# A change to a kernel

A Trainium2 kernel in raw Bass. Each change is traced through the code before it is run; then its result is given, and at the end why.

## The inputs

From the reference program:

~~~python
D_MODEL = 1024
BATCH = 1
SEQ = 512
DEPTH = 1
GRID_W = 64
CTX_LEN = 256
MIX_WIDTH = D_MODEL
HG_WIDTH = MIX_WIDTH // 2
HG_HEADS = 4
HG_KDIM = 128
HG_KEYS = HG_HEADS * HG_KDIM
HG_VDIM = HG_WIDTH // HG_HEADS
SC_WIDTH = MIX_WIDTH - HG_WIDTH
CONV_W = 3
CHUNK = 32
N_EXPERTS = 16
EC_CAPACITY = 2
EXPERT_DFF = 2 * D_MODEL
N_MOD = 6
EPS = 1e-6
IN_COLS = 3 * HG_KEYS + 2 * HG_WIDTH + 3 * SC_WIDTH
PLE_DIM = 256
NSA_HEADS = 8
NSA_GROUPS = 2
NSA_HPG = NSA_HEADS // NSA_GROUPS
HEAD_DIM = 64
CMP_LEN = 32
CMP_STRIDE = 16
CMP_HIDDEN = 256
SEL_LEN = 64
SEL_TOP = 16
WINDOW = 512
Q_BLOCK = 128
FORCE_SCORE = 1e4
CONV_CH = 512
CONV_WIDTH = 31
D_FF = 2816
FFN_CONV_WIDTH = 3
NEG = -1e30
NSA_Q = NSA_HEADS * HEAD_DIM
NSA_KV = 3 * 2 * NSA_GROUPS * HEAD_DIM
NSA_GATE = 3 * NSA_HEADS
CONV_IN = 2 * CONV_CH
MERGE = 2 * D_MODEL
N_IN = NSA_Q + NSA_KV + NSA_GATE + CONV_IN + MERGE
_drawn_inputs = setup_inputs
def setup_inputs(seed=0):
    out = dict(first_inputs(seed))
    for name, value in second_inputs(seed + 1).items():
        if name != "x":
            out[name + "_2"] = value
    return out
def setup_inputs(seed=0):
    import zlib
    import numpy as np
    out = dict(_drawn_inputs(seed))
    spreads = {}
    factors = {'ctx': 7.592,
     'c_ctx': 8.0,
     'norm_mix': 4.583,
     'norm_ffn': 7.118,
     'hg_norm': 8.0,
     'g_mix_2': 2.791,
     'cmp_pos_k_2': 24.063,
     'cmp_pos_v_2': 22.939,
     'conv_b_2': 4.027,
     'conv_ln_g_2': 2.899,
     'conv_ln_b_2': 8.0,
     'b_conv_out_2': 4.956,
     'ffn_conv_b_2': 4.112,
     'g_ple_2': 27.463}
    for name, (base, spread) in spreads.items():
        noise = np.random.default_rng([zlib.crc32(name.encode()), seed]).standard_normal(out[name].shape)
        drawn = base * np.exp(spread * noise) if base else spread * noise
        out[name] = jnp.asarray(drawn.astype(out[name].dtype))
    for name, factor in factors.items():
        out[name] = (out[name] * factor).astype(out[name].dtype)
    return out
~~~

## The kernel

This version passes the check below. Parts that the changes do not touch are left out, as marked.

~~~python
from contextlib import ExitStack
import concourse.bass as bass
from concourse import mybir
F32 = mybir.dt.float32
F32R = mybir.dt.float32r
I32 = mybir.dt.int32
ALU = mybir.AluOpType
ACT = mybir.ActivationFunctionType
AX = mybir.AxisListType
P = 128
T = 512
D = 1024
SLOT = 4096
# ... lines 14 to 20 stand in the diff
    "pe_up", "pe_down", "pe_comb", "pe_sq", "pe_z", "pe_cmp", "pe_att", "pe_val", "pe_mrg", "pe_ffn", "pe_ple", "pe_fin",
# ... lines 22 to 33 left out
def build_program(nc, I, out):
    ctx = ExitStack()
    with ctx:
        s = {n: ctx.enter_context(nc.semaphore("s_" + n)) for n in DMA_SEMS + SEMS}
        at, bank_of, count = {}, {}, {}
        def up(ins, name, *key):
            ins.then_inc(s[name], 1)
            count[name] = at[(name, *key)] = at[name] = count.get(name, 0) + 1
        def so_far(name):
            return count.get(name, 0)
        def val(name, *key):
            return at.get((name, *key) if key else name, 1) if counting else at[(name, *key) if key else name]
        NW = 53200
        M = 24832
# ... lines 48 to 57 left out
        def mem(n, at_=None):
            if at_ is None:
                at_ = cursor[0]
                cursor[0] += n
            assert at_ + n <= NW, (at_, n)
            assert at_ + n <= M or at_ >= M
            return low[:, at_:at_ + n] if at_ < M else high[:, at_ - M:at_ - M + n]
# ... lines 65 to 68 left out
        def own(n, at_):
            if (at_, n) not in full:
                full[at_, n] = lay(f"f_{at_}_{n}", at_, n, F32)
            return full[at_, n][:, :]
        def v3(ap, a):
            return ap.rearrange("p (a b) -> p a b", a=a)
        def flat(ap):
            return ap.rearrange("p a b -> p (a b)")
        slot_at = [SLOT * i for i in range(4)]
        cursor[0] = 4 * SLOT
        ident = mem(128)
        onesD = mem(128)
        onesC = mem(128)
        ones256 = mem(256)
        epst = mem(1)
# ... lines 84 to 92 left out
        small = mem(600)
# ... lines 94 to 97 left out
        XT_AT = cursor[0]
        mem(8 * T)
        XT = v3(own(8 * T, XT_AT), 8)
# ... lines 101 to 126 left out
        MH, ML = v3(memR(2048, M + 14336), 4), v3(memR(2048, M + 4096), 4)
# ... lines 128 to 149 stand in the diff
        lbm, lb0, lb1 = small[:, 24:32], small[:, 32:40], small[:, 40:48]
        top = small[0:16, 144:208]
        U2H, U2L = v3(memR(4096, M), 8), v3(memR(4096, M + 4096), 8)
        r1, rr, rstd2 = mem(512, M + 23136), mem(512, M + 23648), mem(512, M + 19584)
        gain12, rtok, brow = small[:, 560:568], small[:, 568:572], small[:, 576:592]
        q2 = v3(mem(2048, M + 8192), 4)
        KZ = mem(2048, M + 10240).rearrange("p (b g t) -> p b g t", b=2, g=2)
        VS = mem(1024, M + 12288).rearrange("p (b t n) -> p b t n", b=2, t=4)
        GT = v3(mem(96, M + 13312), 4)
        kcat = [v3(mem(1024, M + 13440 + 1024 * i), 2) for i in range(2)]
        CO = v3(own(2048, M + 15488), 4)
        CI = v3(mem(2048, M + 17536), 4)
        RB = [mem(992, M + 21120 + 992 * i).rearrange("p (m g n) -> p m g n", m=16, g=2) for i in range(2)]
        pcs = [mem(256, M + 26752 + 256 * i) for i in range(2)]
        ct = [mem(512, M + 24704 + 512 * i) for i in range(3)]
# ... lines 165 to 171 left out
        st = [small[:, 144 + 24 * i:168 + 24 * i] for i in range(2)]
# ... lines 173 to 186 left out
        ptok = v3(mem(4 * 256, M + 26240), 4)
# ... lines 188 to 193 left out
        col, fill_at, rows0, rows1 = {}, [0] * 5, [], []
# ... lines 195 to 223 left out
        def cols(w, c0, n):
            def parts(slot):
# ... lines 226 to 231 stand in the diff
                return [(dst, w[r0:r0 + nk * P, :].rearrange("(k p) n -> p k n", p=P))]
            return parts
        win, win2, wup = I["w_in"][0], I["w_in_2"][0], I["w_up_2"][0]
        def qparts(slot):
            dst = slot.rearrange("p (k i g c) -> p k i g c", k=8, i=4, g=2)
# ... lines 237 to 245 left out
            def parts(slot):
                v = slot.rearrange("p (k n) -> p k n", k=8)
                return [(v[:, :, 256 * h:256 * h + 256],
                         wup[:, 2816 * h + 256 * c:2816 * h + 256 * c + 256].rearrange("(k p) n -> p k n", p=P))
                        for h in range(2)]
            return parts
        def downparts(h, k0, nk):
            def parts(slot):
                return [(slot[:, 0:512 * nk].rearrange("p (k n) -> p k n", k=nk),
                         I["w_down_2"][0][128 * k0:128 * (k0 + nk), 512 * h:512 * h + 512]
                         .rearrange("(k p) n -> p k n", p=P))]
# ... lines 257 to 260 left out
        chunks = [(cols(win, c0, 512), 4096, True) for c0 in (512, 1536, 1024, 0, 2048, 3072)]
        chunks += [(cols(win, c0, 512), 4096, True) for c0 in (3584, 2560)]
# ... lines 263 to 269 stand in the diff
                   (rows(I["w_conv_out_2"][0], 0, 4), 4096, True), (cols(win2, 3352, 512), 4096, True),
                   (cols(win2, 3864, 512), 4096, True), (cols(I["w_out_2"][0], 0, 512), 4096, True),
                   (cols(I["w_out_2"][0], 512, 512), 4096, True)]
        CG, CV, KV, KVG, Q2, CK1, WO2, GA1, CO2, GB1, WO3 = (N1 + i for i in (0, 1, 2, 3, 4, 5, 7, 8, 10, 11, 13))
# ... lines 274 to 283 left out
        nth = {c: i for i, c in enumerate(divided)}
        pair = [c % 2 for c in range(N1)] + [c % 2 for c in range(NC_ - N1)]
        landed, n_dma = [], [0, 0]
        for c in range(NC_):
            n_dma[pair[c]] += 16 * len(chunks[c][0](own(SLOT, slot_at[2 * pair[c]])))
            landed.append(n_dma[pair[c]])
        def whole(c):
            return own(SLOT, slot_at[2 * pair[c]])
        def high_part(c):
# ... lines 293 to 295 left out
        def quarter(c, i):
            step = chunks[c][1] // 4
# ... lines 298 to 304 stand in the diff
        def v_divide(v, c, pieces=(1, 3)):
            for i in pieces:
                z = quarter(c, i)
                v.wait_ge(s["hi"], val("hi", c, i))
                up(v.tensor_tensor(low_part(c)[:, z], whole(c)[:, z], high_part(c)[:, z].bitcast(F32), ALU.subtract),
                   "lo_v", c, i)
        def g_divide(g, c, pieces=(0, 2)):
            for i in pieces:
                z = quarter(c, i)
                g.wait_ge(s["hi"], val("hi", c, i))
                up(g.tensor_tensor(low_part(c)[:, z], whole(c)[:, z], high_part(c)[:, z].bitcast(F32), ALU.subtract),
                   "lo_g", c, i)
# ... lines 317 to 326 left out
        off = [0, 128, 384, 768]
        offk = [0, 512, 896, 1152]
        def sync(sp):
            def load_chunk(c):
                for dst, src in chunks[c][0](whole(c)):
                    sp.dma_start(dst, src).then_inc(s[f"w{pair[c]}"], 16)
            for i in range(2):
                sp.dma_start(xtok[:, 2 * i:2 * i + 2, :], x_v[:, 2 * i:2 * i + 2, :]).then_inc(s[f"x{i}"], 16)
            sp.wait_ge(s["stage0"], 1)
            for dst, src in rows0:
                sp.dma_start(dst, src).then_inc(s["rows0"], 16)
            for c in range(4):
                for dst, src in cols(I["w_ada"][0], 512 * c, 512)(early[c]):
                    sp.dma_start(dst, src).then_inc(s[f"ada{c}"], 16)
            load_chunk(0)
            sp.dma_start(ctok, I["ctx"][0].rearrange("(t p) d -> p t d", p=P)).then_inc(s["ctx"], 16)
            sp.wait_ge(s["pe_ada"], val("pe_ada", 1))
            load_chunk(1)
            def ada_pieces(n0, n1):
                for n in range(n0, n1):
# ... lines 347 to 354 left out
                    else:
                        sp.wait_ge(s["pe_proj"], val("pe_proj", "cgate", 1, 1))
# ... lines 357 to 359 left out
            for c in range(2, N1 - 1):
                sp.wait_ge(s[freed(c - 2)[0]], val(*freed(c - 2)))
# ... lines 362 to 385 stand in the diff
                    src = I["w_up" if r > 15 else "w_gate"][0, e][128 * part:128 * part + 128, :]
# ... lines 387 to 396 stand in the diff
                if c == UP:
                    sp.wait_ge(s["pe_sq"], val("pe_sq", 3, 7, 0))
                    sp.wait_ge(s["u2l_v"], val("u2l_v", 3, 6))
                    sp.wait_ge(s["u2h"], val("u2h", 3, 7))
                    sp.dma_start(ptok, I["p_2"][0, 0].rearrange("(t p) d -> p t d", p=P)).then_inc(s["ptok"], 16)
# ... lines 402 to 407 left out
        def moe_used(q):
            p, r = divmod(q, 24)
            return ("pe_down", p, r - 16) if r >= 16 else ("pe_up", p, r // 8, r % 8)
# ... lines 411 to 426 left out
        def tensor(pe):
# ... lines 428 to 432 left out
            def take(key, *reader):
                b = turn["order"][turn["i"] % len(turn["order"])]
                turn["i"] += 1
                after(b)
                free[b], bank_of[key] = reader, b
                return banks[b]
            def claim(b, key, *reader):
                after(b)
                free[b], bank_of[key] = reader, b
                return banks[b]
            def hold(key, *reader):
                o = take(key, *reader)
                turn["order"] = [x_ for x_ in turn["order"] if x_ != bank_of[key]]
                return o
            def let_go(key):
                i_ = turn["i"] % len(turn["order"])
                turn["order"] = turn["order"][i_:] + turn["order"][:i_] + [bank_of[key]]
                turn["i"] = 0
            def weights(c, k, nk):
                q = ((k + 1) * 4 - 1) // nk
                for i in (q - 1, q):
                    if i >= 0 and (c, i) not in ready:
                        ready.add((c, i))
                        name = "lo_v" if i % 2 else "lo_g"
                        pe.wait_ge(s[name], val(name, c, i))
            def three(o, wh, wl, xh, xl, first, last):
                pe.matmul(o, wh, xh, start=first, stop=False)
                pe.matmul(o, wl, xh, start=False, stop=False)
                return pe.matmul(o, wh, xl, start=False, stop=last)
            def tiles(c, nk):
                n = chunks[c][1] // nk
                return (z[:, 0:nk * n].rearrange("p (k n) -> p k n", k=nk) for z in (high_part(c), low_part(c)))
            def turn_blocks(o, blocks):
                for n, b in enumerate(blocks):
                    k, m = b.shape[0], b.shape[1]
                    ins = pe.transpose(o[:, m * n:m * n + m] if k == P else o[:, k * n:k * n + k], b, ident[0:k, 0:k])
                return ins
# ... lines 470 to 667 left out
            def square_sum(g, d, key, first, last_, which=0):
                pe.wait_ge(s["sq"], val("sq", g, d, which))
                sq_ = (sq1, sq2, sq3, sq4, sq4)[g - 1][sq_turn[g]]
                sq_turn[g] ^= 1
                up(pe.matmul(banks[bank_of[key]][:, :], onesD, sq_, start=first, stop=last_), "pe_sq", g, d, which)
# ... lines 673 to 732 left out
            def gather(p, k):
                i = p % 2
                o = take(("xs", p, k), "v_gather", "xs", p, k)[:, 0:128]
                pe.wait_ge(s["v_gather"], val("v_gather", "sp", p))
# ... lines 737 to 740 left out
            def gates(p):
# ... lines 742 to 756 stand in the diff
# ... lines 757 to 773 left out
            for p in range(8):
# ... lines 775 to 797 left out
                for kc in range(8):
                    ws = [v3(expert_weights(48 * p + 32 + 2 * kc + e), 2) for e in range(2)]
                    pe.wait_ge(s["hT"], val("hT", p, kc // 2))
                    for k in range(2):
                        for f in range(2):
                            for e in range(2):
                                ins = pe.matmul(o[f][64 * e:64 * e + 64, :], hT[:, 2 * kc + k, 64 * e:64 * e + 64],
# ... lines 805 to 829 stand in the diff
                for k in range(8):
# ... lines 831 to 835 left out
                    for j in range(4):
                        z = slice(128 * j, 128 * j + 128)
# ... lines 838 to 849 stand in the diff
                    ins = three(o[0:m, :], wh[:, k, c0:c0 + m], wl[:, k, c0:c0 + m], U2H[:, k, :], U2L[:, k, :], k == 0, k == 7)
# ... lines 851 to 867 stand in the diff
            columns(KVG, 256, 24, 2)
# ... lines 869 to 875 stand in the diff
                w = v3(whole(c), 16)
                o = take(("cm", w_), "a_cmp", "hid", w_)
                pe.wait_ge(s[f"w{pair[c]}"], landed[c])
                pe.wait_ge(s["v_z"], val("v_z", "rb", w_))
# ... lines 880 to 926 left out
            def values(un):
# ... lines 928 to 938 left out
                for kt in range(4):
                    n = min(kt, 2)
                    reader = "turned_v" if n == 1 else "turned_a"
                    for g in range(2):
                        pe.wait_ge(s[reader], val(reader, un, g, n))
                        ins = pe.matmul(banks[ob][64 * g:64 * g + 64, 128 * kt:512], VS[:, br, kt, 64 * g:64 * g + 64],
# ... lines 945 to 952 stand in the diff
# ... lines 953 to 1082 left out
        def scalar(a):
            def bank(*key):
                return banks[bank_of[key]] if key in bank_of else banks[0]
            def copy(o, i):
                return a.activation(o, i, ACT.Copy)
# ... lines 1088 to 1271 left out
            for p in range(8):
# ... lines 1273 to 1277 left out
                if p:
                    a.wait_ge(s["pe_down"], val("pe_down", p - 1, 7))
# ... lines 1280 to 1282 left out
                a.wait_ge(s["pe_down"], val("pe_down", p, 7))
                if p:
# ... lines 1285 to 1336 stand in the diff
                    ins = a.activation(HID[:, h, :, 0:31], v3(bank("cm", w_)[:, 64 * h:64 * h + 62], 2), ACT.Gelu_apprx_tanh)
# ... lines 1338 to 1492 left out
        def vector(v):
            def bank(*key):
                return banks[bank_of[key]] if key in bank_of else banks[0]
# ... lines 1496 to 1501 stand in the diff
            v.wait_ge(s["pe_pre"], val("pe_pre", "pt"))
# ... lines 1503 to 1515 left out
                up(v.tensor_copy(XT[:, 4:8, 128 * t:128 * t + 128], v3(bank("xt", t, 1)[:, :], 4)), "v_pre", "xt", t, 1)
# ... lines 1517 to 1594 left out
                up(v.tensor_tensor(gE, gE, K, ALU.mult), "v_gla", "ek", d)
# ... lines 1596 to 1642 left out
            def gla(d):
# ... lines 1644 to 1651 left out
                own_wait("v_gla")
                for t in range(4):
                    v.wait_ge(s["pe_scores"], val("pe_scores", d, t))
# ... lines 1655 to 1660 stand in the diff
                        prev = Sring[:, (i - 1) % 7, :, :] if i else S0[:, d, :, :]
# ... lines 1662 to 1671 left out
                                                         op1=ALU.add)
# ... lines 1673 to 1685 stand in the diff
            up(v.tensor_tensor(adaT[:, 16:48, :], bank("adaR")[:, 0:64].rearrange("p (t r) -> p t r", r=2),
                               col["b_ada"][:, 16:48].unsqueeze(2).to_broadcast([P, 32, 2]), ALU.add), "adaT", "rest")
            gla(0)
# ... lines 1689 to 1697 stand in the diff
# ... lines 1698 to 1733 left out
            up(v.tensor_copy(sums, bank("st", 1)[0:64, :]), "v_route", "lg")
# ... lines 1735 to 1768 left out
            own_wait("v_route")
            v.wait_ge(s["pe_route"], val("pe_route", "place"))
            up(v.tensor_tensor(flat(slotT), flat(slotT), bank("place")[:, 0:64], ALU.mult), "v_route", "slotT")
# ... lines 1772 to 1778 stand in the diff
                if p > 1:
                    v.wait_ge(s["pe_gather"], val("pe_gather", "sgT", p - 2))
                else:
# ... lines 1782 to 1790 stand in the diff
                    v.wait_ge(s["pe_up"], val("pe_up", p - 2, 1, 7))
                for k in ks:
                    v.wait_ge(s["pe_gather"], val("pe_gather", "xs", p, k))
                    up(v.tensor_scalar(xsT[p % 2][:, k, :], bank("xs", p, k)[:, 0:128],
                                       mod[:, 2, k:k + 1], adaT[:, 24 + k, 0:1], ALU.mult, ALU.add), "v_gather", "xs", p, k)
            def gates(p):
                v.wait_ge(s["pe_gather"], val("pe_gather", "sgT", p))
# ... lines 1798 to 1816 stand in the diff
# ... lines 1817 to 1821 left out
                for fc in range(4):
                    v.wait_ge(s["a_up"], val("a_up", p, fc))
                    o = ab[:, 512 * fc:512 * fc + 512].rearrange("a (c k p) -> a c p k", c=2, k=2)
                    up(v.tensor_tensor(o, bank("up", p, 1, fc).rearrange("a (c p k) -> a c p k", c=2, k=2),
# ... lines 1826 to 1841 stand in the diff
                    v.wait_ge(s[name], val(name, gen, d - 2))
                f = FTS[gen][d % 2]
                up(v.scalar_tensor_tensor(out=f, in0=XT[:, d, :], scalar=gain[:, d:d + 1], in1=r_, op0=ALU.mult, op1=ALU.mult),
                   "v_norm", gen, d)
# ... lines 1846 to 1864 stand in the diff
                if j == 1:
                    v_divide(v, KV)
            own_wait("v_z")
            up(v.reciprocal(r1, r1), "v_z", "r1")
            own_wait("v_z")
            up(v.tensor_tensor(rstd2, rr, r1, ALU.mult), "v_z", "rstd2")
# ... lines 1871 to 1886 left out
# ... lines 1887 to 1906 stand in the diff
# ... lines 1907 to 1927 left out
            def weights(un, g):
                su, ri = st[un % 2][:, 8:16], st[un % 2][:, 16:24]
                v.wait_ge(s["a_att"], val("a_att", "s", un, g, 3))
                up(v.reciprocal(ri[:, 4 * g:4 * g + 4], su[:, 4 * g:4 * g + 4]), "v_att", "ri", un, g)
# ... lines 1932 to 2092 left out
                up(v.tensor_tensor(XT[:, d, :], XT[:, d, :], fg[d % 2], ALU.add), "xt", "pg", d)
# ... lines 2094 to 2101 left out
        def gpsimd(g):
# ... lines 2103 to 2147 left out
            ):
                g.dma_start(dst, src).then_inc(s["small"], 16)
            g_divide(g, ZF)
# ... lines 2151 to 2172 stand in the diff
                i, br = un // 2, un % 2
# ... lines 2174 to 2211 left out
            for d in range(8):
                if d in (0, 4):
# ... lines 2214 to 2220 stand in the diff
            program(Dry())
# ... lines 2222 to 2249 left out
~~~

## The check

Each version is built for the chip and then run in the instruction-level simulator with its race detector on. The run must end, and the outputs must be finite and agree with the reference within bounds. A version can fail by a data race, a semaphore race, a deadlock, NaN or inf, wrong values, a read of memory that it has not written, or a refusal by the build. The simulator fills memory that was never written with NaN and refuses most reads of bytes that still belong to an earlier tile. The race detector takes semaphore waits and drains, with what follows from them, as order. Queue order serves between TensorE's matmuls and transposes, except in the row-tile case below; on another engine it does not order a compute instruction's write after an earlier compute instruction's read, whatever the distance. It also counts as data races, when nothing orders them, two engines on one PSUM bank and 32-partition quadrant, reads included; two matmuls from different row tiles of one tiling mode into one bank and quadrant; and two Pool instructions in which different Q7 cores both read or both write the same 16 partitions, the cores being counted from each operand's start partition. A wait on an engine's compute instruction covers its earlier compute instructions. Most reads of SBUF or PSUM bytes last written under another tensor's name are refused, padding included.

## Change 1, to the kernel above

~~~diff
--- before.py
+++ after.py
@@ -14,7 +14,7 @@
 EPS = 1e-6
 NEG = -1e30
 DMA_SEMS = (*(f"g{i}" for i in range(6)), "x0", "x1", "rows0", "rows", "small", "ctx", "ada0", "ada1", "ada2", "ada3", "w0", "w1", "ptok", "out",
-            *(f"m{i}" for i in range(12)))
+            *(f"m{i}" for i in range(14)))
 SEMS = (
     "hi", "lo_v", "lo_g", "pe_gla",
     "pe_pre", "pe_ada", "pe_proj", "pe_scores", "pe_scan", "pe_inter", "pe_fill", "pe_mix", "pe_route", "pe_gather",
@@ -128,22 +128,25 @@
         osb, osq = gE, v3(mem(2048, M + 2048), 4)
         sq1 = [mem(512, M + 8192), mem(512, M + 8704)]
         sums = mem(512, M + 9216)[0:64, :]
-        WRm = v3(mem(256, M + 16384), 8)
+        WRm = v3(mem(256, M + 2048), 8)
         wk = [mem(512, M + 9728 + 512 * i)[0:16, :] for i in range(2)]
         ones_row = mem(512, M + 10752)[0:16, :]
-        aff = v3(mem(64, M + 17408), 4)
-        slotT = v3(mem(64, M + 17472), 4)
+        aff = v3(mem(64, M + 15872), 4)
+        slotT = v3(mem(64, M + 15936), 4)
         H2 = v3(mem(4096, M), 4)
         xsT = [v3(mem(1024, M + 4096 + 1024 * i), 8) for i in range(2)]
         Sp = [v3(mem(512, M + 6144 + 512 * i), 4) for i in range(2)]
-        Sg = [v3(mem(512, M + 7168 + 512 * i), 4) for i in range(2)]
-        SgT = [mem(512, M + 8192 + 512 * i) for i in range(2)]
-        ab = mem(2048, M + 9216)
-        hT = v3(mem(2048, M + 11264), 16)
-        moe_slot = [own(2048, 2048 * i if i < 8 else M + 17536 + 2048 * (i - 8)) for i in range(12)]
-        ys = mem(1024, M + 13312)
-        stm = v3(mem(2048, M + 14336), 4)
-        sq2 = [mem(512, M + 16384), mem(512, M + 16896)]
+        Sg = v3(mem(512, M + 7168), 4)
+        SgT = [mem(512, M + 7680 + 512 * i) for i in range(2)]
+        ab = mem(2048, M + 8704)
+        hT = v3(mem(2048, M + 10752), 16)
+        NSLOT = 14
+        moe_slot = [own(2048, 2048 * (i - 6) if i > 5 else M + 16000 + 2048 * ((i + 3) % 6)) for i in range(NSLOT)]
+        ys = mem(1024, M + 12800)
+        stm = v3(mem(2048, M + 13824), 4)
+        sq2 = [mem(512, M + 24704), mem(512, M + 25216)]
+        roots = mem(512, M + 26752)[0:64, :]
+        eps12, nfw = small[0:64, 594:595], small[:, 528:536]
         ss, dec = small[:, 48:54], small[:, 54:118].rearrange("p (h n) -> p h n", h=4)
         last, ssq, red = small[:, 118:122], small[:, 122:138], small[:, 138:142]
         lb, oml, noml = small[:, 0:8], small[:, 8:16], small[:, 16:24]
@@ -226,6 +229,11 @@
                 dst = slot[:, 0:8 * n].rearrange("p (k n) -> p k n", k=8)
                 return [(dst, w[:, c0:c0 + n].rearrange("(k p) n -> p k n", p=P))]
             return parts
+        def quartered(parts):
+            def four_parts(slot):
+                (dst, src), = parts(slot)
+                return [(dst[:, 2 * i:2 * i + 2, :], src[:, 2 * i:2 * i + 2, :]) for i in range(4)]
+            return four_parts
         def rows(w, r0, nk):
             def parts(slot):
                 dst = slot[:, 0:nk * D].rearrange("p (k n) -> p k n", k=nk)
@@ -263,7 +271,7 @@
         chunks += [(cols(I["w_out"][0], 512 * h, 512), 4096, True) for h in range(2)]
         ZF, VI, ZB, QC, GC, GATEC, VC_, GATEB, WO = range(9)
         N1 = len(chunks)
-        chunks += [(cols(win2, 1816, 512), 4096, True), (cols(win2, 1304, 512), 4096, True),
+        chunks += [(quartered(cols(win2, 1816, 512)), 4096, True), (cols(win2, 1304, 512), 4096, True),
                    (cols(win2, 512, 512), 4096, True), (cols(win2, 1024, 280), 2240, True), (qparts, 4096, True),
                    (w1parts(I["w_cmp_k1_2"]), 4096, False), (w1parts(I["w_cmp_v1_2"]), 4096, False),
                    (oparts, 4096, True), (cols(win2, 2328, 512), 4096, True), (cols(win2, 2840, 512), 4096, True),
@@ -298,7 +306,9 @@
             return slice(step * i, step * i + step)
         def a_divide(a, c, pieces=range(4)):
             for i in pieces:
-                if i == 0:
+                if c == CG:
+                    a.wait_ge(s[f"w{pair[c]}"], landed[c] - 16 * (3 - i))
+                elif i == 0:
                     a.wait_ge(s[f"w{pair[c]}"], landed[c])
                 z = quarter(c, i)
                 up(a.activation(high_part(c)[:, z], whole(c)[:, z], ACT.Copy), "hi", c, i)
@@ -362,24 +372,24 @@
                 load_chunk(c)
                 if c < 5:
                     ada_pieces(*((12, 16), (16, 26), (26, 32))[c - 2])
+            sp.wait_ge(s[freed(N1 - 3)[0]], val(*freed(N1 - 3)))
+            load_chunk(N1 - 1)
             sp.wait_ge(s["pe_inter"], val("pe_inter", 1, 3))
             sp.wait_ge(s["a_fill"], val("a_fill"))
             sp.wait_ge(s["v_fill"], val("v_fill"))
             sp.wait_ge(s["g_y"], val("g_y"))
             for i in range(2):
                 sp.dma_start(xres[:, 2 * i:2 * i + 2, :], x_v[:, 2 * i:2 * i + 2, :]).then_inc(s[f"x{i}"], 16)
-            sp.wait_ge(s[freed(N1 - 3)[0]], val(*freed(N1 - 3)))
-            load_chunk(N1 - 1)
             for n in range(384):
                 p, r = divmod(n, 48)
-                if n < 8:
-                    c = N1 - 2 + n // 4
+                if n >= NSLOT:
+                    used = moe_used((n - NSLOT) // 2)
+                    sp.wait_ge(s[used[0]], val(*used))
+                elif n > 5:
+                    c = N1 - 2 + (n - 6) // 4
                     sp.wait_ge(s[freed(c)[0]], val(*freed(c)))
-                elif n < 12:
+                elif n > 2:
                     sp.wait_ge(s["pe_mix"], val("pe_mix", "res", 7))
-                else:
-                    used = moe_used((n - 12) // 2)
-                    sp.wait_ge(s[used[0]], val(*used))
                 e = 2 * p + r % 2
                 if r < 32:
                     part = r % 16 // 2
@@ -387,10 +397,10 @@
                 else:
                     part = (r - 32) // 2
                     src = I["w_down"][0, e][256 * part:256 * part + 256, :].rearrange("(p k) n -> p (k n)", p=P)
-                sp.dma_start(moe_slot[n % 12], src).then_inc(s[f"m{n % 12}"], 16)
+                sp.dma_start(moe_slot[n % NSLOT], src).then_inc(s[f"m{n % NSLOT}"], 16)
             for c in range(N1, NC_):
                 if c < N1 + 2:
-                    sp.wait_ge(s["pe_down"], val("pe_down", 7, 3 + 2 * (c - N1)))
+                    sp.wait_ge(s["pe_down"], val("pe_down", 7, 2 + 2 * (c - N1)))
                 else:
                     sp.wait_ge(s[freed(c - 2)[0]], val(*freed(c - 2)))
                 load_chunk(c)
@@ -742,15 +752,15 @@
                 i = p % 2
                 o = take(("sgT", p), "v_gather", "sgT", p)
                 pe.wait_ge(s["v_gather"], val("v_gather", "sg", p))
-                up(turn_blocks(o, [Sg[i][:, t, :] for t in range(4)]), "pe_gather", "sgT", p)
+                up(turn_blocks(o, [Sg[:, t, :] for t in range(4)]), "pe_gather", "sgT", p)
             def combine(p, d):
                 o = take(("cb", p, d), "xt", "moe", p, d)
                 pe.wait_ge(s["ys"], val("ys", p, 1))
                 pe.wait_ge(s["v_gather"], val("v_gather", "sgT", p))
                 up(pe.matmul(o[:, :], ys[:, 128 * d:128 * d + 128], SgT[p % 2], start=True, stop=True), "pe_comb", p, d)
             def expert_weights(n):
-                pe.wait_ge(s[f"m{n % 12}"], 16 * (n // 12 + 1))
-                return moe_slot[n % 12]
+                pe.wait_ge(s[f"m{n % NSLOT}"], 16 * (n // NSLOT + 1))
+                return moe_slot[n % NSLOT]
             def expert_up(p, kind, k):
                 if k == 0:
                     for fc in range(4):
@@ -805,25 +815,17 @@
                                                 ws[e][:, k, 512 * f:512 * f + 512], start=kc + k == 0,
                                                 stop=kc == 7 and k == 1)
                     up(ins, "pe_down", p, kc)
-            turn["order"], turn["i"] = [6, 7, 0, 1, 2, 3, 4, 5], 0
-            hold(("st", 2), "a_fin1", "r1")
-            hold(("st", 2, "g"), "a_fin1", "r1")
+            st2 = claim(6, ("st", 2), "a_fin1", "root")
+            turn["order"], turn["i"] = [7, 0, 1], 0
             def two_sums(d):
-                square_sum(2, d, ("st", 2), d == 0, d == 7, 0)
-                square_sum(2, d, ("st", 2, "g"), d == 0, d == 7, 1)
-            for n in range(4):
-                combine(7, 2 * n)
-                combine(7, 2 * n + 1)
-                if n:
-                    two_sums(2 * n - 2)
-                    two_sums(2 * n - 1)
-            two_sums(6)
-            two_sums(7)
-            let_go(("st", 2))
-            let_go(("st", 2, "g"))
+                pe.wait_ge(s["sq"], val("sq", 2, d, 0))
+                if d == 0:
+                    pe.wait_ge(s["v_fin1"], val("v_fin1", "nfw"))
+                pe.matmul(st2[0:32, :], nfw[:, d:d + 1].to_broadcast([P, 32]), sq2[d % 2], start=d == 0, stop=d == 7)
+                up(pe.matmul(st2[32:64, :], onesD[:, 0:32], sq2[d % 2], start=d == 0, stop=d == 7), "pe_sq", 2, d, 0)
             def u2_ready(gen, k):
                 pe.wait_ge(s["u2h"], val("u2h", gen, k))
-                name = "u2l_g" if k % 2 else "u2l_v"
+                name = "u2l_g" if k % 2 and gen > 1 else "u2l_v"
                 pe.wait_ge(s[name], val(name, gen, k))
             def four(c, os_, gen, xh=None, xl=None):
                 wh, wl = tiles(c, 8)
@@ -838,12 +840,32 @@
                         ins = three(os_[j][:, :], wh[:, k, z], wl[:, k, z], U2H[:, k, :] if xh is None else xh[k],
                                     U2L[:, k, :] if xl is None else xl[:, k, :], k == 0, k == 7)
                 return ins
-            up(four(CG, [take(("cg2", j), "a_z", "cg", j) for j in range(4)], 1), "pe_z", "cg")
+            for d in range(3):
+                combine(7, d)
+            cg = [claim(2 + j, ("cg2", j), "v_z", "cgm", j) for j in range(4)]
+            wh, wl = tiles(CG, 8)
+            for k in range(8):
+                weights(CG, k, 8)
+                u2_ready(1, k)
+                for j in range(4):
+                    z = slice(128 * j, 128 * j + 128)
+                    ins = three(cg[j][:, :], wh[:, k, z], wl[:, k, z], U2H[:, k, :], U2L[:, k, :], k == 0, k == 7)
+                if k < 5:
+                    combine(7, k + 3)
+                two_sums(k)
+            up(ins, "pe_z", "cg")
             for j in range(4):
-                o = take(("ci", j), "v_z", "ci", j)
+                if j == 1:
+                    for name, row in (("rr", 0), ("r1", 32)):
+                        o = take((name,), "a_fin1", name)
+                        pe.wait_ge(s["v_fin1"], val("v_fin1", "rr"))
+                        up(pe.matmul(o[:, :], ident[row:row + 32, row:row + 1].to_broadcast([32, P]), roots[row:row + 32, :],
+                                     start=True, stop=True), "pe_z", name)
+                    turn["order"], turn["i"] = [6, 1, 7, 2, 3, 4, 5, 0], 0
+                o = claim(0, ("ci", j), "v_z", "ci", j) if j == 0 else take(("ci", j), "v_z", "ci", j)
                 up(project(o[:, :], CV, j, U2H, U2L), "pe_z", "ci", j)
             def columns(c, c0, m, i):
-                o = take(("ct", i), "a_z", "ct", i)
+                o = take(("ct", i), "v_z", "ct", i)
                 wh, wl = tiles(c, 8)
                 for k in range(8):
                     weights(c, k, 8)
@@ -851,17 +873,18 @@
                 up(ins, "pe_z", "ct", i)
             def to_tokens(i, m):
                 o = take(("tk", i), "v_z", "tk", i)
-                pe.wait_ge(s["a_z"], val("a_z", "ct", i))
+                name = "a_z" if i == 2 else "v_z"
+                pe.wait_ge(s[name], val(name, "ct", i))
                 for t in range(4):
                     ins = pe.transpose(o[:, m * t:m * t + m], ct[i][0:m, 128 * t:128 * t + 128], ident[0:m, 0:m])
                 up(ins, "pe_z", "tk", i)
             for w_ in range(2):
-                o = take(("kcat", w_), "a_z", "kcat", w_)
+                o = take(("kcat", w_), "v_z", "kcr", w_)
                 up(project(o[:, :], KV, w_, U2H, U2L), "pe_z", "kcat", w_)
-            o = take(("kz", 0), "a_z", "kz", 0)
+            o = take(("kz", 0), "v_z", "kz", 0)
             up(project(o[:, :], KV, 2, U2H, U2L), "pe_z", "kz", 0)
             columns(KV, 384, 128, 0)
-            o = take(("kz", 1), "a_z", "kz", 1)
+            o = take(("kz", 1), "v_z", "kz", 1)
             up(project(o[:, :], KVG, 0, U2H, U2L), "pe_z", "kz", 1)
             to_tokens(0, 128)
             columns(KVG, 128, 128, 1)
@@ -869,7 +892,7 @@
             to_tokens(1, 128)
             to_tokens(2, 24)
             for i in range(4):
-                o = take(("q2", i), "a_z", "q2", i)
+                o = take(("q2", i), "v_z", "q2", i)
                 up(project(o[:, :], Q2, i, U2H, U2L), "pe_z", "q2", i)
             for w_ in range(2):
                 c = CK1 + w_
@@ -945,8 +968,7 @@
                                         Tb[:, 1280 * g + offk[kt]:1280 * g + offk[kt] + 512 - 128 * kt],
                                         start=br == 0 and kt == 0, stop=False, skip_group_check=True)
                 up(ins, "pe_val", un)
-            pe.wait_ge(s["a_z"], val("a_z", "q2", 3))
-            pe.wait_ge(s["v_z"], val("v_z", "tk", 2))
+            pe.wait_ge(s["v_z"], val("v_z", "q2", 3))
             scores(0, 0)
             compressed(0)
             scores(0, 1)
@@ -1285,52 +1307,38 @@
                     a.wait_ge(s["pe_comb"], val("pe_comb", p - 1, 7))
                 for f in range(2):
                     up(copy(ys[:, 512 * f:512 * f + 512], bank("y", p, f)[:, :]), "ys", p, f)
-            for d in range(8):
+            a.activation(small[:, 592:593], epst, ACT.Sqrt)
+            a_divide(a, CG, [0])
+            for d in range(8):
+                a.wait_ge(s["xt"], val("xt", "moe", 7, d))
+                a.wait_ge(s["v_fin1"], val("v_fin1", "gain"))
+                up(a.activation(U2H[:, d, :], XT[:, d, :], ACT.Copy, scale=gain12[:, d:d + 1]), "u2h", 1, d)
                 square(2, d, ("moe", 7, d))
-                square(2, d, ("moe", 7, d), 1, col["norm_final"][:, d:d + 1])
-            a.wait_ge(s["v_fin1"], val("v_fin1", "rrs"))
-            up(a.activation(rr, rr, ACT.Sqrt), "a_fin1", "rr")
+                if d < 3:
+                    a_divide(a, CG, [d + 1])
+            a_divide(a, CV)
+            a.wait_ge(s["pe_sq"], val("pe_sq", 2, 7, 0))
+            up(a.activation(roots, bank("st", 2)[0:64, :], ACT.Sqrt, bias=eps12), "a_fin1", "root")
             def normed(gen, d):
                 a.wait_ge(s["v_norm"], val("v_norm", gen, d))
                 up(copy(U2H[:, d, :], FTS[gen][d % 2]), "u2h", gen, d)
-            for d in range(8):
-                if d % 2 == 0:
-                    a_divide(a, CG, [d // 2])
-                normed(1, d)
-            up(a.activation(r1, bank("st", 2)[:, :], ACT.Ln, bias=epst), "a_fin1", "ln")
-            a.wait_ge(s["a_fin1"], val("a_fin1", "ln"))
-            up(a.activation(r1, r1, ACT.Exp, scale=-0.5), "a_fin1", "r1")
-            def evac(i, m, func):
-                a.wait_ge(s["pe_z"], val("pe_z", "ct", i))
-                up(a.activation(ct[i][0:m, :], bank("ct", i)[0:m, :], func), "a_z", "ct", i)
-            def key_rows(br):
-                a.wait_ge(s["pe_z"], val("pe_z", "kz", br))
-                a.wait_ge(s["v_z"], val("v_z", "kz0"))
-                for g in range(2):
-                    ins = copy(KZ[64 * g:64 * g + 64, br, g, :], bank("kz", br)[64 * g:64 * g + 64, :])
-                up(ins, "a_z", "kz", br)
-            a_divide(a, CV)
-            a.wait_ge(s["pe_z"], val("pe_z", "cg"))
+            for name, o in (("rr", rr), ("r1", r1)):
+                a.wait_ge(s["pe_z"], val("pe_z", name))
+                up(copy(o, bank(name)[:, :]), "a_fin1", name)
             for j in range(4):
-                up(a.activation(CO[:, j, :], bank("cg2", j)[:, :], ACT.Sigmoid), "a_z", "cg", j)
+                a.wait_ge(s["v_z"], val("v_z", "cgm", j))
+                up(a.activation(CO[:, j, :], CO[:, j, :], ACT.Sigmoid), "a_z", "cg", j)
             a_divide(a, KV)
             for w_ in range(2):
-                a.wait_ge(s["pe_z"], val("pe_z", "kcat", w_))
+                a.wait_ge(s["v_z"], val("v_z", "kcr", w_))
                 for g in range(2):
                     for l2 in range(2):
-                        ins = copy(kcat[w_][64 * l2:64 * l2 + 64, g, 0:512 - l2],
-                                   bank("kcat", w_)[64 * g:64 * g + 64, l2:512])
+                        ins = copy(kcat[w_][64 * l2:64 * l2 + 64, g, 0:512 - l2], ct[w_][64 * g:64 * g + 64, l2:512])
                 up(ins, "a_z", "kcat", w_)
             a_divide(a, KVG)
-            key_rows(0)
-            evac(0, 128, ACT.Copy)
-            key_rows(1)
             a_divide(a, Q2)
-            evac(1, 128, ACT.Copy)
-            evac(2, 24, ACT.Sigmoid)
-            for i in range(4):
-                a.wait_ge(s["pe_z"], val("pe_z", "q2", i))
-                up(a.activation(q2[:, i, :], bank("q2", i)[:, :], ACT.Copy, scale=0.125), "a_z", "q2", i)
+            a.wait_ge(s["v_z"], val("v_z", "ct", 2))
+            up(a.activation(ct[2][0:24, :], ct[2][0:24, :], ACT.Sigmoid), "a_z", "ct", 2)
             for w_ in range(2):
                 a.wait_ge(s["pe_cmp"], val("pe_cmp", "h", w_))
                 for h in range(2):
@@ -1496,6 +1504,8 @@
             def own_wait(name):
                 v.wait_ge(s[name], max(1, so_far(name)))
             up(v.memset(flat(stage), 0.0), "stage0")
+            v.memset(eps12[0:32, :], EPS * EPS)
+            v.memset(eps12[32:64, :], EPS)
             up(v.memset(flat(CP), 0.0), "cp0")
             v.wait_ge(s["a_pre"], val("a_pre", "rs"))
             up(v.reciprocal(ss[:, 0:4], ss[:, 0:4]), "v_pre", "rs")
@@ -1655,6 +1665,9 @@
                     if t > 1:
                         v.wait_ge(s["pe_gla"], val("pe_gla", "o", d, t - 2))
                     up(v.copy_predicated(v3(scT[t % 2], 4), mk, v3(bank("sc", d, t)[:, :], 4)), "v_gla", "sc", d, t)
+                if d:
+                    v_divide(v, GATEB)
+                    convolved(0)
                 for i in range(16):
                     n = 15 - i if d else i
                     if i < 15:
@@ -1673,13 +1686,13 @@
                         up(ins, "state", d, i)
                     if d == 0 and i in (5, 9):
                         v_divide(v, VC_, [1 if i == 5 else 3])
-                    if d and i in (0, 1):
-                        convolved(2 + i)
                     if d and i in (1, 5, 9, 13):
                         j = i // 4
                         v.wait_ge(s["pe_fill"], val("pe_fill", "b", j))
                         v.wait_ge(s["v_fill"], val("v_fill", "y2", j))
                         up(v.tensor_tensor(ymix[:, j, :], bank("cv", "b", j)[:, :], ymix[:, j, :], ALU.mult), "v_fill", "yb", j)
+                    if d and i in (1, 3, 6):
+                        convolved({1: 1, 3: 2, 6: 3}[i])
                     if d and i in (6, 10):
                         v_divide(v, WO, [1 if i == 6 else 3])
             v.wait_ge(s["pe_ada"], val("pe_ada", "rest"))
@@ -1689,9 +1702,6 @@
             gates(1)
             for j in range(1, 4):
                 gated(j)
-            v_divide(v, GATEB)
-            for j in range(2):
-                convolved(j)
             gla(1)
             v.wait_ge(s["pe_inter"], val("pe_inter", 1, 3))
             for t in range(4):
@@ -1772,7 +1782,6 @@
             def gather_masks(p):
                 i = p % 2
                 s4 = Sp[i].rearrange("p t (e s) -> p t e s", e=2)
-                g4 = Sg[i].rearrange("p t (e s) -> p t e s", e=2)
                 io = iota1.unsqueeze(1).unsqueeze(1).to_broadcast([P, 4, 2, 64])
                 sl = slotT[:, :, 2 * p:2 * p + 2].unsqueeze(3).to_broadcast([P, 4, 2, 64])
                 af = aff[:, :, 2 * p:2 * p + 2].unsqueeze(3).to_broadcast([P, 4, 2, 64])
@@ -1782,9 +1791,11 @@
                     v.wait_ge(s["v_route"], val("v_route", "slotT"))
                 up(v.tensor_tensor(s4, io, sl, ALU.is_equal), "v_gather", "sp", p)
             def gate_mask(p):
-                s4, g4 = (z.rearrange("p t (e s) -> p t e s", e=2) for z in (Sp[p % 2], Sg[p % 2]))
+                s4, g4 = (z.rearrange("p t (e s) -> p t e s", e=2) for z in (Sp[p % 2], Sg))
                 af = aff[:, :, 2 * p:2 * p + 2].unsqueeze(3).to_broadcast([P, 4, 2, 64])
                 v.wait_ge(s["v_gather"], val("v_gather", "sp", p))
+                if p:
+                    v.wait_ge(s["pe_gather"], val("pe_gather", "sgT", p - 1))
                 up(v.tensor_tensor(g4, s4, af, ALU.mult), "v_gather", "sg", p)
             def gather(p, ks):
                 if p > 1:
@@ -1798,19 +1809,22 @@
                 if p > 1:
                     v.wait_ge(s["pe_comb"], val("pe_comb", p - 2, 7))
                 up(v.tensor_copy(SgT[p % 2], bank("sgT", p)[:, :]), "v_gather", "sgT", p)
-            def combine(p, d0):
-                for d in (d0, d0 + 1):
+            def combine(p, ds):
+                for d in ds:
                     v.wait_ge(s["pe_comb"], val("pe_comb", p, d))
                     up(v.scalar_tensor_tensor(out=XT[:, d, :], in0=bank("cb", p, d)[:, :], scalar=adaT[:, 40 + d, 0:1],
                                               in1=XT[:, d, :], op0=ALU.mult, op1=ALU.add), "xt", "moe", p, d)
+            up(v.tensor_tensor(gain12, col["norm_final"], col["g_mix"], ALU.mult), "v_fin1", "gain")
+            up(v.tensor_tensor(nfw, col["norm_final"], col["norm_final"], ALU.mult), "v_fin1", "nf2")
+            own_wait("v_fin1")
+            up(v.tensor_scalar(nfw, nfw, EPS, 1.0 / D, ALU.add, ALU.mult), "v_fin1", "nfw")
             gather_masks(0)
             gather(0, range(8))
             gate_mask(0)
             gates(0)
             for p in range(8):
                 if p:
-                    for d in range(0, 8, 2):
-                        combine(p - 1, d)
+                    combine(p - 1, range(8))
                 if p < 7:
                     gather_masks(p + 1)
                     gate_mask(p + 1)
@@ -1826,16 +1840,14 @@
                                        stm[:, fc, :].rearrange("a (c p k) -> a c p k", c=2, k=2), ALU.mult), "v_up", p, fc)
                 if p < 7:
                     gather(p + 1, range(4, 8))
-            for n in range(4):
-                combine(7, 2 * n)
-            v.wait_ge(s["pe_sq"], val("pe_sq", 2, 7, 1))
-            up(v.tensor_scalar(rr, bank("st", 2)[:, :], EPS, EPS * EPS, ALU.mult, ALU.add), "v_fin1", "rr0")
-            own_wait("v_fin1")
-            up(v.tensor_tensor(rr, rr, bank("st", 2, "g")[:, :], ALU.add), "v_fin1", "rrs")
-            v.wait_ge(s["a_fin1"], val("a_fin1", "rr"))
-            up(v.reciprocal(rr, rr), "v_fin1", "rr")
-            up(v.tensor_tensor(gain12, col["norm_final"], col["g_mix"], ALU.mult), "v_fin1", "gain")
-            own_wait("v_fin1")
+            for d in range(8):
+                combine(7, [d])
+                v.wait_ge(s["u2h"], val("u2h", 1, d))
+                v.wait_ge(s["xt"], val("xt", "moe", 7, d))
+                up(v.scalar_tensor_tensor(out=U2L[:, d, :], in0=XT[:, d, :], scalar=gain12[:, d:d + 1],
+                                          in1=U2H[:, d, :].bitcast(F32), op0=ALU.mult, op1=ALU.subtract), "u2l_v", 1, d)
+                if d in (1, 4):
+                    v_divide(v, CG, [1 if d == 1 else 3])
             def normed(gen, d, gain, r_):
                 if d > 1:
                     name = "u2l_g" if d % 2 else "u2l_v"
@@ -1846,19 +1858,22 @@
                 if d % 2 == 0:
                     v.wait_ge(s["u2h"], val("u2h", gen, d))
                     up(v.tensor_tensor(U2L[:, d, :], f, U2H[:, d, :].bitcast(F32), ALU.subtract), "u2l_v", gen, d)
-            v.wait_ge(s["xt"], val("xt", "moe", 7, 7))
-            for d in range(8):
-                if d in (2, 6):
-                    v_divide(v, CG, [d // 2])
-                normed(1, d, gain12, rr)
             v.memset(KZ.rearrange("p b g t -> p (b g t)"), 0.0)
             up(v.memset(small[:, 208:400], 0.0), "v_z", "kz0")
             v_divide(v, CV)
+            v.wait_ge(s["a_fin1"], val("a_fin1", "root"))
+            up(v.reciprocal(roots, roots), "v_fin1", "rr")
+            v.wait_ge(s["pe_z"], val("pe_z", "cg"))
+            v.wait_ge(s["a_fin1"], val("a_fin1", "rr"))
+            for j in range(4):
+                up(v.tensor_tensor(CO[:, j, :], bank("cg2", j)[:, :], rr, ALU.mult), "v_z", "cgm", j)
             v.wait_ge(s["a_fin1"], val("a_fin1", "r1"))
             for j in range(4):
                 v.wait_ge(s["pe_z"], val("pe_z", "ci", j))
+                up(v.tensor_tensor(CI[:, j, :], bank("ci", j)[:, :], rr, ALU.mult), "v_z", "ci", j)
                 v.wait_ge(s["a_z"], val("a_z", "cg", j))
-                up(v.tensor_tensor(CI[:, j, :], bank("ci", j)[:, :], CO[:, j, :], ALU.mult), "v_z", "ci", j)
+                own_wait("v_z")
+                up(v.tensor_tensor(CI[:, j, :], CI[:, j, :], CO[:, j, :], ALU.mult), "v_z", "cm", j)
                 for d in (2 * j, 2 * j + 1):
                     up(v.scalar_tensor_tensor(out=XT[:, d, :], in0=XT[:, d, :], scalar=col["norm_final"][:, d:d + 1], in1=r1,
                                               op0=ALU.mult, op1=ALU.mult), "v_z", "x2", d)
@@ -1887,20 +1902,42 @@
             def to_tokens(i, o, m):
                 v.wait_ge(s["pe_z"], val("pe_z", "tk", i))
                 up(v.tensor_copy(o, v3(bank("tk", i)[:, 0:4 * m], 4)), "v_z", "tk", i)
-            conv_taps(4)
+            def scaled(o, key, m=P):
+                v.wait_ge(s["pe_z"], val("pe_z", *key))
+                return v.tensor_tensor(o, bank(*key)[0:m, :], rr[0:m, :], ALU.mult)
+            def key_rows(br):
+                v.wait_ge(s["pe_z"], val("pe_z", "kz", br))
+                v.wait_ge(s["v_z"], val("v_z", "kz0"))
+                for g in range(2):
+                    ins = v.tensor_tensor(KZ[64 * g:64 * g + 64, br, g, :], bank("kz", br)[64 * g:64 * g + 64, :],
+                                          rr[64 * g:64 * g + 64, :], ALU.mult)
+                up(ins, "v_z", "kz", br)
+            up(scaled(ct[0], ("kcat", 0)), "v_z", "kcr", 0)
+            conv_taps(2)
+            up(scaled(ct[1], ("kcat", 1)), "v_z", "kcr", 1)
             v_divide(v, KVG)
+            key_rows(0)
             v.wait_ge(s["a_z"], val("a_z", "kcat", 1))
-            v.wait_ge(s["u2l_g"], val("u2l_g", 1, 7))
             for w_, pos in enumerate((col["pos_k"], col["pos_v"])):
                 for m in range(16):
                     ins = v.tensor_scalar(RB[w_][:, m, :, :], kcat[w_][:, :, 2 * m:2 * m + 481:16], pos[:, m:m + 1], None, ALU.add)
                 up(ins, "v_z", "rb", w_)
-            conv_taps(12)
+            up(scaled(ct[0], ("ct", 0)), "v_z", "ct", 0)
+            conv_taps(4)
+            key_rows(1)
             to_tokens(0, VS[:, 0, :, :], 128)
             v_divide(v, Q2)
-            conv_taps(16)
+            conv_taps(4)
+            up(scaled(ct[1], ("ct", 1)), "v_z", "ct", 1)
+            up(scaled(ct[2][0:24, :], ("ct", 2), 24), "v_z", "ct", 2)
+            conv_taps(2)
             to_tokens(1, VS[:, 1, :, :], 128)
             to_tokens(2, GT, 24)
+            for i in range(4):
+                conv_taps(5)
+                v.wait_ge(s["pe_z"], val("pe_z", "q2", i))
+                up(v.scalar_tensor_tensor(out=q2[:, i, :], in0=bank("q2", i)[:, :], scalar=0.125, in1=rr, op0=ALU.mult,
+                                          op1=ALU.mult), "v_z", "q2", i)
             conv_taps(24)
             v.wait_ge(s["pe_cmp"], val("pe_cmp", "o", 0))
             for g in range(2):
@@ -2151,22 +2188,21 @@
             for d in range(1, 8, 2):
                 g.wait_ge(s["uh"], val("uh", d))
                 up(g.tensor_tensor(UL[:, d, :], HF[:, d, :], UH[:, d, :].bitcast(F32), ALU.subtract), "ul_g", d)
-            for c in (VI, ZB, QC, GC, GATEC, VC_, GATEB):
+            for c in (VI, ZB, QC, GC, GATEC, VC_):
                 g_divide(g, c)
+            g.wait_ge(s["v_gla"], val("v_gla", "gates", 1))
+            g_divide(g, GATEB)
             for j in range(4):
                 g.wait_ge(s["a_fill"], val("a_fill", "yh", j))
                 up(g.tensor_tensor(YL[:, j, :], ymix[:, j, :], YH[:, j, :].bitcast(F32), ALU.subtract), "g_y", j)
-            for c in (WO, WO + 1):
-                g_divide(g, c)
+                if j < 2:
+                    g_divide(g, WO, [2 * j])
+            g_divide(g, WO + 1)
             def normed(gen, d):
                 if d % 2:
                     g.wait_ge(s["u2h"], val("u2h", gen, d))
                     up(g.tensor_tensor(U2L[:, d, :], FTS[gen][1], U2H[:, d, :].bitcast(F32), ALU.subtract), "u2l_g", gen, d)
-            for d in range(8):
-                if d in (0, 4):
-                    g_divide(g, CG, [d // 2])
-                normed(1, d)
-            for c in (CV, KV, KVG, Q2):
+            for c in (CG, CV, KV, KVG, Q2):
                 g_divide(g, c)
             def weights(un, g_):
                 Pb, ri = PS[un % 2], st[un % 2][:, 16:24]
@@ -2214,7 +2250,7 @@
                     g_divide(g, PG, [d // 2])
                 normed(4, d)
             g_divide(g, PG + 1)
-        FTS = {1: [mem(512, M + 22112), mem(512, M + 22624)], 2: [mem(512, M + 20096), mem(512, M + 20608)],
+        FTS = {2: [mem(512, M + 20096), mem(512, M + 20608)],
                3: [mem(512, M + 25216), mem(512, M + 25728)], 4: [mem(512, M + 24704), mem(512, M + 25216)]}
         counting = True
         for program in (tensor, scalar, vector, gpsimd):
~~~

### Trace

1. The hunks in order.
- `DMA_SEMS`: `m0`..`m13` in place of `m0`..`m11`.
- Layout: `WRm`, `aff`, `slotT`, one `Sg` instead of two, `SgT`, `ab`, `hT`, `ys`, `stm`, `sq2` move; 14 `moe_slot`; new `roots`, `eps12`, `nfw`.
- `quartered(cols(...))` makes chunk `CG` four DMAs; `a_divide` gets a wait per piece for `CG` on `w{pair}`.
- `sync`: last `w_out` chunk before the `xres` loads; slot waits use `NSLOT`; `pe_down` indices 2 and 4.
- TensorE: single `Sg`; `st2` in bank 6; `CG` projected on unnormalised U2, interleaved with `combine(7, d)` and `two_sums`; `rr`, `r1` broadcast by matmul.
- ScalarE: direct `U2H`, `Sqrt` into `roots`, evacuations removed.
- VectorE: `GATEB` division and `convolved` moved into `gla(1)`; `gate_mask` wait; `U2L`; scaling by `rr` at evacuation.
- GpSimd: a wait before `GATEB`, `WO` division interleaved, `normed(1)` removed; `FTS` loses gen 1.

2. Layout sums, in words from M: `Sg` 7168-7680, `SgT` 7680-8704, `ab` 8704-10752, `hT` 10752-12800, `ys` 12800-13824, `stm` 13824-15872, `aff` 15872-15936, `slotT` 15936-16000. Slots 3, 4, 5, 0, 1, 2 follow at 16000, 18048, 20096, 22144, 24192, 26240 and end at 28288. NW - M = 53200 - 24832 = 28368, so they fit. Slots 6-13 fill 0-16384, which is 4 * SLOT. The live MoE buffers do not overlap. `WRm` at M+2048 lies inside `H2`; the lines that order router reads against `H2` writes are left out. What lay at M+22144 before slots 0-2 load is left out too.

3. Do the last MoE slots free before `CG` lands? n = 370, 371 use slots 6, 7 (r = 34, 35, kc 1); 372, 373 use 8, 9 (kc 2); 376, 377 use 12, 13 (kc 4). `val("pe_down", 7, 2 + 2 * (c - N1))` gives 2 and 4, which cover both slot pairs. The refill wait `moe_used((n - NSLOT) // 2)` subtracts an even number, so pairs stay aligned. Closed.

4. `quartered` yields four `(dst, src)` pairs, each of 2 of 8 k-rows, 1024 words per partition. `load_chunk(CG)` runs `for dst, src in chunks[c][0](whole(c)): sp.dma_start(dst, src).then_inc(s[f"w{pair[c]}"], 16)`. `pair[CG]` is 0, so four DMAs go out back to back on `w0` with no wait between them. Let B be the value of `w0` before them; `landed[CG]` = B + 64.

The reader is `a.wait_ge(s[f"w{pair[c]}"], landed[c] - 16 * (3 - i))`: B+16 for i = 0, B+32 for i = 1, B+48 for i = 2, B+64 for i = 3. It then runs `a.activation(high_part(c)[:, z], whole(c)[:, z], ACT.Copy)` on quarter i.

Could B+16 be met without DMA 0 having landed? The Trainium skill, on DMA, says that completion is not FIFO per issuing engine, that each participating SDMA engine posts its own +1, and that two DMAs in flight sharing a semaphore let a wait for the earlier one be filled by the later one's increments. With 128 partitions each DMA has k = 16. Twelve increments from DMA 0 plus four from DMA 1 reach B+16 while four engines of DMA 0 still write partitions of quarter 0. The waits for i = 1 and 2 have the same hole; only B+64 requires everything.

5. Does something else order the four DMAs? `load_chunk` has no wait in its inner loop, and all four are issued from SP after the one `pe_down` wait. The a-side has no other semaphore for the pieces. The same page says one queue does not order two DMAs. The printed neighbours behave otherwise: `x0` and `x1` are separate semaphores, and `ada{c}` and `m{i}` have one semaphore per in-flight buffer. Other chunks wait for the full `landed[c]`; the next load on `w0` comes only after `freed(c - 2)`. So the partial wait on `w0` is a new fault: different increments can meet it, and the read of `whole(CG)` is then unordered with its write.

6. VectorE and GpSimd read `whole(CG)` after `hi` of the piece, so they inherit the same hole. It adds no separate cause.

7. Does the interleaving on TensorE hang? `combine(7, 0..2)` go first. At k = 0 piece 0 is needed; k = 2 gives q = 11 // 8 = 1, so `lo_v` piece 1, which VectorE issues after d = 1. k = 6 gives q = 3, so piece 3, issued after d = 4; `combine(7, 4)` was issued at k = 1. `u2_ready(1, k)` needs `xt` of d = k, whose combine came earlier. `two_sums(k)` frees `sq2` for d = k + 2. No cycle. For gen 1 the odd rows now wait on `u2l_v`, and VectorE writes all eight. Closed.

8. Banks: `combine(7, d)` runs over 7, 0, 1, 7, 0, 1, 7, 0; `rr` then takes 1 and `r1` takes 7, so the two row tiles (partitions 0 and 32) write different banks. `st2` has two column tiles in bank 6, in quadrants 0 and 1, with a start flag per quadrant; the zero region is per bank and quadrant, so neither clears the other. The next user of bank 6, `ci` 1, waits on `a_fin1` `root`. Closed.

9. Values: rows 0-31 of `st2` hold the mean of x²(nf² + EPS), with bias EPS²; rows 32-63 hold the mean of x², with bias EPS (taking `onesD` as 1/D; its fill is left out). The removed code formed EPS·mean + EPS² + the second sum, which is the same. `eps12` is written by two memsets at VectorE's start, and later VectorE semaphores that reach ScalarE cover them. Tap counts: 4+12+16+24 = 56 before, 2+4+4+2+20+24 = 56 now. Closed.

10. `ct[0]` holds raw `kcat` and later the `ct` 0 result. VectorE's second write follows `v.wait_ge(s["a_z"], val("a_z", "kcat", 1))`, which covers ScalarE's reads of both. `sq2` shares these bytes; its last matmul read precedes the `pe_z` `cg` increment that VectorE waits on. Closed.

11. `yb` j runs at i = 1, 5, 9, 13 and needs `convolved(j)`, placed before the loop and at 1, 3, 6: in time each trip. Where TensorE issues fill "b" is left out, so nothing is concluded there.

12. Weighing: the certain finding is step 4, four DMAs in flight on `w0` with waits at B+16, B+32 and B+48. It is visible in the program on any schedule. The resulting unordered read of `whole(CG)` is its consequence, which makes a data-race report the second candidate. The unseen placements (`WRm`, early slots 0-2) rank lower. The forecast is that the version fails with a semaphore race on `w0`, at the first `a_divide(a, CG, [0])`.

Verdict before the run: it fails with a semaphore race (chance of passing: 6 in 100).

### Result

The version failed with a semaphore race.

~~~text
SemaphoreRace: Activation (I-1517) waits for semaphore $116 s_w0 >= 96, which can be met by SP (I-923) (incremented it to 96) and also by SP (I-926) (incremented it to 144): on hardware the wait may pass after either.
~~~

## Trying a fix

Step 4 found this. The five earlier chunks of pair 0 leave `w0` at 80, so Activation's wait for 96 is piece 0 of `CG`; I-923 and I-926 are its first and fourth DMAs. Each quarter needs a semaphore of its own, outside `landed`.

~~~diff
--- before.py
+++ after.py
@@ -15,5 +15,5 @@
 NEG = -1e30
 DMA_SEMS = (*(f"g{i}" for i in range(6)), "x0", "x1", "rows0", "rows", "small", "ctx", "ada0", "ada1", "ada2", "ada3", "w0", "w1", "ptok", "out",
-            *(f"m{i}" for i in range(14)))
+            *(f"m{i}" for i in range(14)), *(f"cgq{i}" for i in range(4)))
 SEMS = (
     "hi", "lo_v", "lo_g", "pe_gla",
@@ -294,5 +294,6 @@
         landed, n_dma = [], [0, 0]
         for c in range(NC_):
-            n_dma[pair[c]] += 16 * len(chunks[c][0](own(SLOT, slot_at[2 * pair[c]])))
+            if c != CG:
+                n_dma[pair[c]] += 16 * len(chunks[c][0](own(SLOT, slot_at[2 * pair[c]])))
             landed.append(n_dma[pair[c]])
         def whole(c):
@@ -308,5 +309,5 @@
             for i in pieces:
                 if c == CG:
-                    a.wait_ge(s[f"w{pair[c]}"], landed[c] - 16 * (3 - i))
+                    a.wait_ge(s[f"cgq{i}"], 16)
                 elif i == 0:
                     a.wait_ge(s[f"w{pair[c]}"], landed[c])
@@ -339,6 +340,7 @@
         def sync(sp):
             def load_chunk(c):
-                for dst, src in chunks[c][0](whole(c)):
-                    sp.dma_start(dst, src).then_inc(s[f"w{pair[c]}"], 16)
+                for i, (dst, src) in enumerate(chunks[c][0](whole(c))):
+                    name = f"cgq{i}" if c == CG else f"w{pair[c]}"
+                    sp.dma_start(dst, src).then_inc(s[name], 16)
             for i in range(2):
                 sp.dma_start(xtok[:, 2 * i:2 * i + 2, :], x_v[:, 2 * i:2 * i + 2, :]).then_inc(s[f"x{i}"], 16)
~~~

Each `cgq` semaphore receives one DMA's 16 increments, so its wait can be met by that quarter alone. Later chunks on `w0` count on from 80, matching `landed`. Four more semaphores must fit among the 256 on the core, of which some are reserved, which is likely with `w0` at number 116. The main risk is a second fault that the first one hid, in the moved buffers or the left-out lines of the new evacuation order. Chance of passing: 70 in 100.

The patched version passed the check.

The run confirms that four separate semaphores, with `CG` left out of `n_dma`, remove the race, and that no second fault shows in the simulator; the patched version was not run on a chip. It cures the fault, adds no further order and keeps the four early pieces, at the price of four semaphores. The printed waits on the other chunks use full totals, so none needs mending. No hunk was tested alone.

## Why change 1 failed

The deciding rule is in the Trainium skill's DMA page, which step 4 applied: each participating engine posts its own increment, so a wait for only some of the DMAs in flight on one semaphore can be met by the others. Before the change, `CG` was one DMA, and ScalarE waited for all of `landed[CG]` before piece 0.

The hazard is real on a chip. That page reports stale reads on trn2 when two DMAs in flight shared a semaphore; here ScalarE could copy old bytes as weights.

The trace in hindsight. The forecast was right. Steps 4 and 5 decided it and hold.

Step 10 is false in "its last matmul read precedes the `pe_z` `cg` increment". `up(ins, "pe_z", "cg")` attaches to the last `three` matmul at k = 7, and `two_sums(7)` is issued after that one. The order that protects `sq2` is `pe_sq` 2, 7, 0, then `root` on ScalarE, then VectorE's wait on `a_fin1` `root`, before any `ct` write.

Steps 2, 9 and 11 leave points to omitted lines. The patched version changes only the `CG` semaphores, so its pass settles the placement doubts for the simulator.

To carry over. When one load is split into several DMAs so that its reader can start early, check that each partial wait has a semaphore of its own, or that the increments it does not count are ordered after the wait or after the increments it counts. With all the DMAs in flight, a count below the full total on a shared one does not say which DMA landed.
